# A change to a kernel

A Trainium2 kernel in raw Bass. Each change is traced through the code before it is run; then its result is given, and at the end why.

## The inputs

From the reference program:

~~~python
D_MODEL = 1024
BATCH = 1
SEQ = 512
DEPTH = 1
EPS = 1e-6
SGU_CHUNK = 128
SGU_GROUPS = 8
SGU_WIDTH = D_MODEL
SGU_GROUP_DIM = SGU_WIDTH // SGU_GROUPS
GLA_HEADS = 4
GLA_DK = D_MODEL // 2
GLA_DV = D_MODEL
GLA_HEAD_DK = GLA_DK // GLA_HEADS
GLA_HEAD_DV = GLA_DV // GLA_HEADS
GLA_LOWRANK = 16
GLA_GATE_NORMALIZER = 16.0
GLA_CHUNK = 64
D_FF = -(-(8 * D_MODEL) // (3 * 256)) * 256
IN_SIZES = (SGU_WIDTH, SGU_WIDTH, GLA_DK, GLA_DK, GLA_DV, GLA_DV, GLA_LOWRANK, D_MODEL, D_MODEL)
IN_COLS = 2 * SGU_WIDTH + 2 * GLA_DK + 2 * GLA_DV + GLA_LOWRANK + 2 * D_MODEL
kernel_name = "hybrid_gmlp_gla_gated_merge"
_drawn_inputs = setup_inputs
def setup_inputs(seed: int = 0) -> dict:
    key = jax.random.key(seed)
    ks = jax.random.split(key, 24)
    L = DEPTH
    nrm = jax.random.normal
    def dense(k, fan_in, fan_out):
        return nrm(k, (L, fan_in, fan_out), jnp.float32) * fan_in ** -0.5
    def gain(k, d):
        return 1.0 + 0.05 * nrm(k, (L, d), jnp.float32)
    return {
        "x": nrm(ks[0], (BATCH, SEQ, D_MODEL), jnp.float32),
        "norm1_w": gain(ks[1], D_MODEL),
        "w_in": dense(ks[2], D_MODEL, IN_COLS),
        "b_in": 0.02 * nrm(ks[3], (L, IN_COLS), jnp.float32),
        "sgu_ln_w": gain(ks[4], SGU_WIDTH),
        "sgu_ln_b": 0.02 * nrm(ks[5], (L, SGU_WIDTH), jnp.float32),
        "sgu_w": 0.5 * SGU_CHUNK ** -0.5 * nrm(ks[6], (L, SGU_GROUPS, SGU_CHUNK, SGU_CHUNK), jnp.float32),
        "sgu_b": 1.0 + 0.1 * nrm(ks[7], (L, SGU_GROUPS, SGU_CHUNK), jnp.float32),
        "w_gk2": dense(ks[8], GLA_LOWRANK, GLA_DK),
        "b_gk": 0.1 * nrm(ks[9], (L, GLA_DK), jnp.float32),
        "gla_norm_w": gain(ks[10], GLA_HEAD_DV),
        "w_branch_a": dense(ks[11], SGU_WIDTH, D_MODEL),
        "w_branch_b": dense(ks[12], GLA_DV, D_MODEL),
        "w_out": dense(ks[13], D_MODEL, D_MODEL),
        "norm2_w": gain(ks[14], D_MODEL),
        "w_ffn_gate": dense(ks[15], D_MODEL, D_FF),
        "w_ffn_up": dense(ks[16], D_MODEL, D_FF),
        "w_ffn_down": dense(ks[17], D_FF, D_MODEL),
        "final_norm_w": 1.0 + 0.05 * nrm(ks[18], (D_MODEL,), jnp.float32),
    }
def setup_inputs(seed=0):
    import zlib
    import numpy as np
    out = dict(_drawn_inputs(seed))
    spreads = {}
    factors = {'b_in': 3.514,
     'sgu_ln_w': 8.0,
     'sgu_ln_b': 38.011,
     'b_gk': 4.032,
     'gla_norm_w': 3.379,
     'sgu_b': 2.785,
     'norm2_w': 2.834}
    for name, (base, spread) in spreads.items():
        noise = np.random.default_rng([zlib.crc32(name.encode()), seed]).standard_normal(out[name].shape)
        drawn = base * np.exp(spread * noise) if base else spread * noise
        out[name] = __import__('jax').numpy.asarray(drawn.astype(out[name].dtype))
    for name, factor in factors.items():
        out[name] = (out[name] * factor).astype(out[name].dtype)
    return out
~~~

## The kernel

This version passes the check below. Parts that the changes do not touch are left out, as marked.

~~~python
from contextlib import ExitStack
import numpy as np
import concourse.bass as bass
from concourse import mybir
ALU = mybir.AluOpType
ACT = mybir.ActivationFunctionType
F32 = mybir.dt.float32
F32R = mybir.dt.float32r
BF16 = mybir.dt.bfloat16
U8 = mybir.dt.uint8
P = 128
SEQ = 512
D = 1024
TT = SEQ // P
KD = D // P
# ... lines 16 to 18 left out
CHUNK = 64
# ... lines 20 to 28 left out
HALF = 512
# ... lines 30 to 37 left out
PAIRS = FFN_IT - 1
HT = SEQ // 2
# ... lines 40 to 50 left out
LAST_FFN = MERGE_PAIRS + PAIRS
# ... lines 52 to 55 left out
MERGE_LOADS = ((MERGE_PAIRS + 1) // 2 * 16, MERGE_PAIRS // 2 * 16)
N_FORMED, N_HIGH, N_LOW = 11, 12, 9
A_FORMED, A_HIGH, A_LOW, A_REFILL, A_STORED = N_FORMED + 4, N_HIGH + 4, N_LOW + 4, 6, 64
K_QK, K_LR, K_R, K_U, K_GA, K_GB, K_BGK, K_GN, K_N1, K_N2, K_END = 0, 8, 9, 17, 25, 33, 41, 45, 47, 55, 63
# ... lines 60 to 65 stand in the diff
def build(nc, x, x_t, wstream, w_lr, cols, vbias, lnw, lnb, sgub, sgu_wt, w_gk2, ident_d, causal_d, finalw, out):
    with ExitStack() as ctx:
        def sb(name, kb, shape, dtype=F32):
            return nc.alloc_sbuf_tensor_at(name, shape, dtype, offset=BASE + int(kb * KB))
        def sem(name):
            return ctx.enter_context(nc.semaphore(name))
        def at(p, k, o=0):
            i, c = p
            return c * k + o if i is None else i * (2 * k) + (c * k + o)
# ... lines 75 to 90 stand in the diff
        mu2 = sb("mu2", 178, [P, 2 * HT])
        h = sb("h", 80, [P, TT, D])
        hn = sb("hn", 96, [P, 2, D])
        cq = sb("cq", 96, [P, 4, 2, HT])
        silp = sb("silp", 104, [P, 4, HT])
        fw = sb("fw", 108, [P, D])
        p1 = sb("p1", 108, [P, 2 * HT])
        u2 = sb("u2", 110, [P, 2 * HT])
        u3 = sb("u3", 205, [P, 2 * HT])
# ... lines 100 to 115 left out
        dq = [sb(f"dq{n}", kb, [P, 4, 2, HT]) for n, kb in enumerate((96, 112))]
        sum_raw = [sb(f"sum_raw{n}", 160 + 8 * n, [P, 4, HT]) for n in range(3)]
        sum_raw.append(sb("sum_raw3", 64, [P, KD, SEQ])[:, 0:4, HT:SEQ])
        raw_out = [sb(f"raw_out{s}", 120 + 16 * s, [P, BLK]) for s in range(2)]
# ... lines 120 to 134 stand in the diff
            return row_lo[name][:, :, :] if rows else op_lo[name][:, :, :, :]
        def weights_of(name, c, rows):
# ... lines 137 to 141 left out
        weighed_h = sb("weighed_h", 181, [P, HALF])
# ... lines 143 to 186 left out
        acc = ctx.enter_context(nc.psum_tensor("acc", [P, 8, HALF], F32))
        bank = [acc[:, b, :] for b in range(8)]
        chain = acc[:, 4:6, :].rearrange("p a (k n) -> p a k n", k=4)
# ... lines 190 to 195 stand in the diff
        xt_landed = [None] + [sem(f"xt_landed{q}") for q in range(1, 4)]
# ... lines 197 to 239 left out
        s_formed, op_high, s_low, plain_low = sem("s_formed"), sem("op_high"), sem("s_low"), sem("plain_low")
        osq_hi_ready, osq_lo_ready, ones_split = sem("osq_hi_ready"), sem("osq_lo_ready"), sem("ones_split")
        t_formed, t_high, t_low = sem("t_formed"), sem("t_high"), sem("t_low")
        product_done, taken, joined = sem("product_done"), sem("taken"), sem("joined")
        silp_ready, pair_ready = sem("silp_ready"), sem("pair_ready")
        first_ms_ready = sem("first_ms_ready")
        h0_low = sem("h0_low")
# ... lines 247 to 252 stand in the diff
            a1, a2 = act[:, KD * m:KD * m + 4, :], act[:, KD * m + 4:KD * m + 8, :]
# ... lines 254 to 261 left out
        def _(sp):
# ... lines 263 to 278 left out
            def pair_weights(src, c):
                for hf, landed in enumerate((k1_landed[c], k2_landed[c])):
                    ks = slice(4 * hf, 4 * hf + 4)
                    sp.dma_start(wp[c][:, :, ks, :], src.rearrange("a p (k n) -> p a k n", k=KD)[:, :, ks, :]
                                 ).then_inc(landed, 16)
# ... lines 284 to 289 left out
            for n in range(4):
                dst = mt_raw[n] if n < 3 else mt4
# ... lines 292 to 325 left out
            def sum_back(p, n):
                m = (p - LAST_FFN) // 2
                dst = sum_raw[n][:, :, :].rearrange("p k t -> p (k t)") if n < 3 else sum_raw[n]
# ... lines 329 to 528 left out
        def _(a):
# ... lines 530 to 546 left out
            def split_turned(t):
                for hf in range(2):
                    a.wait_ge(turned_w, 2 * t + hf + 1)
                    ks, ts = slice(4 * hf, 4 * hf + 4), slice(t * P, (t + 1) * P)
# ... lines 551 to 670 left out
                a.wait_ge(ms_done, i + 1)
                a.activation(rs[:, :], bank[2][:, :], ACT.Sqrt, bias=eps).then_inc(osd_ready, 1)
# ... lines 673 to 680 stand in the diff
                a.activation(high_of(name, rows), weights_of(name, c, rows), ACT.Copy).then_inc(op_high, 1)
# ... lines 682 to 685 left out
            def a22_high(c, n, rows=False):
                plain_high("A22", c, k2_landed, n, rows)
            def s_high(name, src, formed, rows=False):
                a.wait_ge(s_formed, formed)
                if rows:
                    src = row_diff if name == "S3" else row_chain
# ... lines 692 to 708 left out
            a.activation(xt_hi[:, 0:4, HT:SEQ], mt4[:, :, :], ACT.Copy).then_inc(t_high, 1)
            def gates_of(p):
                a.wait_ge(joined, 5 * p)
# ... lines 712 to 736 left out
            def refill_t(p, n, src):
# ... lines 738 to 742 left out
                a.activation(mt_hi[n][:, :, :] if n < 3 else xt_hi[:, 0:4, HT:SEQ], src, ACT.Copy).then_inc(t_high, 1)
            def merged_high(u):
# ... lines 745 to 747 left out
                ts = slice(2 * u, 2 * u + 2)
                a.activation(mg_hi[:, ts, :], sg_a[:, ts, :], ACT.Copy).then_inc(mg_hi_ready, 1)
# ... lines 750 to 752 left out
            def merge_pair(p):
                c = (p - 1) % 2
                n, nn = (p + 1) // 2 * 16, (p + 2) // 2 * 16
# ... lines 756 to 772 left out
                a.wait_ge(product_done, 7 * p - 4)
# ... lines 774 to 780 stand in the diff
                    a.wait_ge(s_formed, 4 * p - 4)
# ... lines 782 to 803 left out
            a.wait_ge(joined, 5 * MERGE_PAIRS)
# ... lines 805 to 859 left out
            def pair_silu(p):
                a.wait_ge(joined, at(p, 5))
                a.wait_ge(taken, at(p, 2))
                a.activation(silp[:, :, :], cq[:, :, 0, :], ACT.Silu).then_inc(silp_ready, 1)
            def take_p1(p, first=False):
                a.wait_ge(product_done, at(p, 7, 1 - 7))
                if not first:
                    a.wait_ge(joined, at(p, 5, 1 - 10))
                a.activation(p1[:, :], bank[0][:, :], ACT.Copy).then_inc(taken, 1)
            def take_c11(p, first=False):
# ... lines 870 to 872 left out
                a.activation(cq[:, 0, :, :], bank[0][:, :].rearrange("p (g t) -> p g t", g=2), ACT.Copy).then_inc(taken, 1)
            def act_high(m, s):
                a.activation(ah[s][:, :, :], act[:, K_PLAIN + 2 * m:K_PLAIN + 2 * m + 2, :], ACT.Copy).then_inc(ah_ready, 1)
            def pair(p, c, n, nn, first=False, renewed=None, q=None):
                n, nn = n + MERGE_LOADS[c], nn + MERGE_LOADS[1 - c]
                rows = renewed is not None
                if not first:
                    a.wait_ge(product_done, at(p, 7, -7))
                    s_high("S2", chain, at(p, 4, 3 - 4))
                take_p1(p, first)
                if renewed is not None:
                    act_x(p[1], 1, renewed, slice(0, 4), slice(0, HT))
                if not first:
                    pair_silu((p[0], p[1] - 1))
                a.wait_ge(product_done, at(p, 7, 2 - 7))
                a22_high(c, n)
# ... lines 889 to 895 stand in the diff
                take_c11(p, first)
                if renewed is not None:
# ... lines 898 to 902 left out
                s_high("S3", diff, at(p, 4, 2), rows)
                a12_high(1 - c, nn, rows)
                if q is not None and q < PAIRS:
# ... lines 906 to 914 left out
            def act_x(p, product, m, ks, ts):
                a.wait_ge(product_done, 7 * p + product - 7)
                k = KD * m + ks.start
                a.activation(xt_hi[:, ks, ts], act[:, k:k + 4, ts], ACT.Copy).then_inc(refill_high, 1)
            def act_t(p, n):
                a.wait_ge(sum_landed[n], 16 * ((p - LAST_FFN) // 2 + 1))
                a.wait_ge(product_done, 7 * p + (2, 3, 4, 6)[n] - 7)
                dst = tb_hi[n][:, :, :] if n < 3 else xt_hi[:, 0:4, HT:SEQ]
                a.activation(dst, sum_raw[n][:, :, :], ACT.Copy).then_inc(t_high, 1)
            def down_c11(p):
# ... lines 925 to 931 left out
                a.activation(dq[(p - LAST_FFN - 1) % 2][:, 0, :, :], bank[0][:, :].rearrange("p (g t) -> p g t", g=2), ACT.Copy).then_inc(taken, 1)
            def down_pair(p):
                c, m = p % 2, (p - LAST_FFN - 1) // 2
                n, nn = loads(p), loads(p + 1)
# ... lines 936 to 952 left out
                if last:
                    act_high(1, 1)
                    a.wait_ge(plain_low, 3 * LAST_PAIR)
                    down_high(B_DOWN, 0, s_formed, 4 * LAST_PAIR)
# ... lines 957 to 963 stand in the diff
                down_c11(p)
# ... lines 965 to 968 left out
                if not last:
                    a.wait_ge(product_done, 7 * p - 1)
                    s_high("S1", chain, 4 * p + 1, True)
                    s_high("S3", diff, 4 * p + 2, True)
                    a12_high(1 - c, nn, True)
            pair((None, MERGE_PAIRS + 1), 0, 16, 16, first=True)
# ... lines 975 to 983 left out
            a.wait_ge(joined, 5 * LAST_PAIR)
# ... lines 985 to 988 left out
            for t in range(TT):
                a.wait_ge(acc_done, 24 + 2 * t + 1)
                a.activation(sq_junk2[:, 0:HALF], bank[2 * t][:, :], ACT.Square, accum_out=ms[:, t:t + 1]).then_inc(sq_sum, 1)
# ... lines 992 to 995 left out
                a.activation(sq_junk2[:, HALF:D], bank[2 * t + 1][:, :], ACT.Square, accum_out=second_sum[:, t:t + 1]).then_inc(sq_sum, 1)
# ... lines 997 to 1004 left out
        def _(v):
# ... lines 1006 to 1023 left out
            def low_turned(t):
                for hf in range(2):
                    v.wait_ge(xt_hi_ready, 4 + 2 * t + hf + 1)
                    ks, ts = slice(4 * hf, 4 * hf + 4), slice(t * P, (t + 1) * P)
# ... lines 1028 to 1070 left out
            x11, x12 = xw[:, 0:4, 0:HT], xw[:, 0:4, HT:SEQ]
            x21, x22 = xw[:, 4:8, 0:HT], xw[:, 4:8, HT:SEQ]
# ... lines 1073 to 1199 left out
                v.tensor_tensor(ch, df, weights_of("A22", c, rows), ALU.add).then_inc(s_formed, 1)
# ... lines 1201 to 1219 left out
            v.wait_ge(s_low, 1)
# ... lines 1221 to 1223 left out
            v.wait_ge(s_low, 2)
# ... lines 1225 to 1251 left out
            def t_low_of(m, n):
                src = rt[m][n][:, :, :] if n < 2 else quarters((ya, yb)[m])[3 - n if n == 2 else 0]
                hi = mt_hi[n][:, :, :] if n < 3 else xt_hi[:, 0:4, HT:SEQ]
# ... lines 1255 to 1268 stand in the diff
            def merge_c22(p):
# ... lines 1270 to 1273 left out
                v.wait_ge(joined, 5 * p - 3)
# ... lines 1275 to 1281 stand in the diff
            def merged_sum(u):
                v.wait_ge(branch_taken, 4 + u + 1)
                ts = slice(2 * u, 2 * u + 2)
                v.tensor_tensor(sg_a[:, ts, :], sg_a[:, ts, :], sg_b[:, ts, :], ALU.add).then_inc(msum_ready, 1)
# ... lines 1286 to 1289 left out
            def merged_low(u):
# ... lines 1291 to 1293 left out
                ts = slice(2 * u, 2 * u + 2)
                v.tensor_tensor(mg_lo[:, ts, :], sg_a[:, ts, :], mg_hi[:, ts, :], ALU.subtract).then_inc(mg_ready, 1)
            def merge_pair(p):
                c, nn = (p - 1) % 2, (p + 2) // 2 * 16
# ... lines 1298 to 1306 left out
                if p > 1:
                    s_low_of("S2", chain, 7 * p - 2)
                    v.wait_ge(s_low, 4 * p - 1)
# ... lines 1310 to 1382 left out
            def ffn_t_low(n, dst, high):
                v.wait_ge(t_high, N_HIGH + n + 1)
                v.tensor_tensor(dst, tf[n][:, :, :], high, ALU.subtract).then_inc(t_low, 1)
# ... lines 1386 to 1392 left out
            v.wait_ge(s_low, 4 * MERGE_PAIRS + 1)
# ... lines 1394 to 1399 left out
            ffn_t_low(1, tb_lo[1][:, :, :], tb_hi[1][:, :, :])
# ... lines 1401 to 1403 left out
            s_low_of("S2", chain, 7 * MERGE_PAIRS + 3)
            v.wait_ge(s_low, 4 * MERGE_PAIRS + 2)
            form_s4(0)
            ffn_t_low(2, tb_lo[2][:, :, :], tb_hi[2][:, :, :])
            s_low_of("S3", diff, 7 * MERGE_PAIRS + 4)
# ... lines 1409 to 1422 stand in the diff
            def join_c22(p, first=False):
                if not first:
# ... lines 1425 to 1433 stand in the diff
            def act_low(m, s):
# ... lines 1435 to 1437 left out
            def act_sums(q):
                m = (q - FIRST_SUMS) // 2
                x11, x12, x21, x22 = act_quarters(m)
                t1, t2, t3, t4 = (act_sum[k][:, :, :] for k in SUM_TILES[m])
                if q == FIRST_SUMS:
                    v.wait_ge(pair_ready, 3)
                    v.tensor_tensor(t1, x12, x11, ALU.subtract).then_inc(t_formed, 1)
                    v.wait_ge(t_formed, A_FORMED + 1)
                    v.tensor_tensor(t2, x22, t1, ALU.subtract).then_inc(t_formed, 1)
                if q == FIRST_SUMS + 1:
                    v.wait_ge(t_formed, A_FORMED + 2)
                    v.wait_ge(t_stored, A_STORED + 32)
                    v.tensor_tensor(t3, x22, x12, ALU.subtract).then_inc(t_formed, 1)
                    v.tensor_tensor(t4, x21, t2, ALU.subtract).then_inc(t_formed, 1)
                if q == FIRST_SUMS + 2:
                    v.wait_ge(pair_ready, 7)
                    v.wait_ge(t_stored, A_STORED + 64)
                    v.tensor_tensor(t1, x12, x11, ALU.subtract).then_inc(t_formed, 1)
                    v.tensor_tensor(t3, x22, x12, ALU.subtract).then_inc(t_formed, 1)
                if q == FIRST_SUMS + 3:
                    v.wait_ge(t_formed, A_FORMED + 5)
                    v.wait_ge(t_stored, A_STORED + 64 + 32)
                    v.tensor_tensor(t2, x22, t1, ALU.subtract).then_inc(t_formed, 1)
                    v.wait_ge(t_formed, A_FORMED + 7)
                    v.tensor_tensor(t4, x21, t2, ALU.subtract).then_inc(t_formed, 1)
            def act_t_low_of(m, n):
                v.wait_ge(t_high, A_HIGH + 4 * m + n + 1)
                v.tensor_tensor(tb_lo[n][:, :, :], sum_raw[n][:, :, :], tb_hi[n][:, :, :], ALU.subtract).then_inc(t_low, 1)
            def pair(p, c, nn, first=False, q=None):
                nn, rows = nn + MERGE_LOADS[1 - c], q == PAIRS
                if not first:
                    form_s2(c)
                    join_c12((p[0], p[1] - 1))
# ... lines 1471 to 1479 stand in the diff
                if not first:
                    join_u3(p)
                join_c22(p, first)
# ... lines 1483 to 1485 left out
                if q == PAIRS:
# ... lines 1487 to 1493 stand in the diff
                v.wait_ge(s_low, at(p, 4, 1))
            def down_c22(p):
# ... lines 1496 to 1501 left out
                v.wait_ge(joined, 5 * p - 3)
                down_quarter(p, 3, 2, u3)
            def down_quarter(p, n, b, u):
                v.tensor_tensor(dq[(p - LAST_FFN - 1) % 2][:, n, :, :], bank[b][:, :].rearrange("p (g t) -> p g t", g=2),
# ... lines 1506 to 1512 stand in the diff
            def down_pair(p):
# ... lines 1514 to 1526 left out
                v.wait_ge(s_low, 4 * p - 1)
# ... lines 1528 to 1532 left out
                else:
                    v.wait_ge(s_low, 4 * p)
# ... lines 1535 to 1587 left out
        def _(pe):
# ... lines 1589 to 1605 left out
            def block_N(s, lh, ll, first, last, before=None, between=None, pause=False, resumed=False):
                wh, wl = wn(w_hi, s), wn(w_lo, s)
                for t in range(TT):
                    if before is not None:
                        before(t)
                    for hf in range(2):
                        cs = slice(hf * HALF, (hf + 1) * HALF)
                        for k in range(2):
                            ts = slice(t * P, (t + 1) * P)
                            dst = bank[2 * t + hf][:, :]
                            pe.matmul(dst, lh[:, k, ts], wh[:, k, cs], start=(first and k == 0), stop=False, skip_group_check=resumed)
                            pe.matmul(dst, lh[:, k, ts], wl[:, k, cs], start=False, stop=False, skip_group_check=resumed)
                            mm = pe.matmul(dst, ll[:, k, ts], wh[:, k, cs], start=False, stop=((last or pause) and k == 1),
                                           skip_group_check=resumed)
# ... lines 1620 to 1660 left out
            for k in range(2):
                mm = first_products(1, k, xw_hi, w_lo)
# ... lines 1663 to 1677 left out
            for k in range(KD):
                pe.matmul(bank[4][:, :], lr_w[:, k, :], xt_hi[:, k, :], start=(k == 0), stop=False)
                mm = pe.matmul(bank[4][:, :], lr_w[:, k, :], xt_lo[:, k, :], start=False, stop=(k == KD - 1))
# ... lines 1681 to 1700 left out
            for i in range(HEADS):
# ... lines 1702 to 1705 left out
                def mix(q):
                    w = swt[:, bass.ds(i * 2 + q, 1), :].rearrange("p a t -> p (a t)")
                    for n in range(TT):
                        mm = pe.matmul(bank[4 - q][:, n * P:(n + 1) * P], vns[:, n, q * P:(q + 1) * P], w,
# ... lines 1710 to 1718 left out
                for t in range(TT):
                    mm = pe.transpose(bank[4][:, t * P:(t + 1) * P], rest[:, 2 * t:2 * t + 2, :].rearrange("p c t -> p (c t)"),
                                      ident[:, :])
                mm.then_inc(kend_turned, 1)
                for n in range(NCH):
                    r0 = (n % 2) * CHUNK
                    mm = pe.matmul(bank[5][r0:r0 + CHUNK, n * CHUNK:(n + 1) * CHUNK], cum[:, n, :], expb[:, n, :],
                                   start=True, stop=True)
                for t in range(TT):
                    mm = pe.matmul(bank[5][0:CHUNK, t * P + CHUNK:(t + 1) * P], kx[:, t, :], expb[:, 2 * t + 1, :],
# ... lines 1729 to 1738 left out
                for q in range(2):
                    qs = slice(q * P, (q + 1) * P)
                    for t in range(TT):
                        ts = slice(t * P, (t + 1) * P)
                        mm = pe.matmul(bank[6 + q][:, ts], vst[:, t, qs], sct[:, t, :],
                                       start=(t == 0), stop=(t == 0), skip_group_check=True)
                        if t > 0:
                            if q == 0:
                                pe.wait_ge(state_ready, i * 3 + t)
                            mm = pe.matmul(bank[6 + q][:, ts], state[:, t - 1, qs],
                                           expb[:, 2 * t:2 * t + 2, :].rearrange("p c t -> p (c t)"),
                                           start=False, stop=True, skip_group_check=True)
                    mm.then_inc(o_done, 1)
# ... lines 1752 to 1763 left out
            for j in range(2):
                arrived(B_MERGE + j)
                for t in range(2):
# ... lines 1767 to 1770 left out
                        pe.wait_ge(osd_ready, HEADS)
# ... lines 1772 to 1793 stand in the diff
                pe.wait_ge(plain_low, 3 * p - 2)
# ... lines 1795 to 1798 left out
                if renewed is not None:
                    pe.wait_ge(refill_low, 3 * renewed + 1)
                product("A11", x11, 0, True)
                pe.wait_ge(s_low, 4 * p - 3)
# ... lines 1803 to 1805 left out
                else:
                    pe.wait_ge(joined, 5 * p - 5)
# ... lines 1808 to 1826 stand in the diff
                    pe.wait_ge(refill_low, 3 * renewed + 2)
                product("A12", x21, 0, False)
                pe.wait_ge(plain_low, 3 * p)
                pe.wait_ge(joined, 5 * p - 3)
                if p == 1:
# ... lines 1832 to 1838 stand in the diff
                    pe.wait_ge(refill_low, 3 * renewed + 3)
                product("S4", x22, 2, False)
            for p in range(1, MERGE_PAIRS + 1):
                merge_pair(p)
            for j in range(4):
# ... lines 1844 to 1846 left out
                def quarters_taken(t):
                    if j == 0 and t == 0:
                        pe.wait_ge(taken, 2 * MERGE_PAIRS)
                    if j == 0 and t == 1:
                        pe.wait_ge(joined, 5 * MERGE_PAIRS)
# ... lines 1852 to 1860 left out
            wh, wl = wk(w_hi, 0), wk(w_lo, 0)
# ... lines 1862 to 1888 left out
            for t in range(2):
                for k in range(KD):
                    for w in (wh, wl):
                        pe.matmul(bank[t][:, s1], w[:, k, t * P:(t + 1) * P], xt_hi[:, k, s1],
                                  start=(k == 0 and w is wh), stop=False)
            pe.wait_ge(xt_ready, 4 + 6)
            for t in range(2):
                for k in range(KD):
                    mm = pe.matmul(bank[t][:, s1], wh[:, k, t * P:(t + 1) * P], xt_lo[:, k, s1], start=False, stop=(k == KD - 1))
# ... lines 1898 to 1904 stand in the diff
                if first:
# ... lines 1906 to 1908 left out
                product("A11", x11, 0, True)
                pe.wait_ge(s_low, p * 4 + (1 - 4))
                if first:
                    pe.wait_ge(t_low, N_LOW + 1)
                    pe.wait_ge(act_ready, 1)
                else:
                    pe.wait_ge(joined, p * 5 - 5)
                product("S1", t1, 2, True)
                pe.wait_ge(s_low, p * 4 + ((2 if first else 3) - 4))
# ... lines 1918 to 1929 stand in the diff
                pe.wait_ge(plain_low, p * 3)
# ... lines 1931 to 1937 stand in the diff
            pair(MERGE_PAIRS + 1, True)
            with pe.Fori(MERGE_PAIRS + 2, LAST_FFN + 1) as p:
                pair(p)
            def down_product(name, x, b, start):
                wh, wl = row_hi[name], row_lo[name]
                for t in range(2):
# ... lines 1944 to 1953 stand in the diff
                m = (p - LAST_FFN - 1) // 2
# ... lines 1955 to 1960 left out
                down_product("A11", x11, 0, True)
                pe.wait_ge(s_low, 4 * p - 3)
                pe.wait_ge(joined, 5 * p - 5)
                if renewed:
                    pe.wait_ge(t_low, A_LOW + 2 * m + 1)
                down_product("S1", t1, 2, True)
# ... lines 1967 to 1977 stand in the diff
                    pe.wait_ge(refill_low, A_REFILL + 5 * m + 3)
                down_product("A12", x21, 0, False)
                pe.wait_ge(plain_low, 3 * p)
# ... lines 1981 to 1987 stand in the diff
                    pe.wait_ge(refill_low, A_REFILL + 5 * m + 5)
                down_product("S4", x22, 2, False)
            for p in range(LAST_FFN + 1, LAST_PAIR + 1):
                down_pair(p)
            def down(m, s, first=False, last=False, pause=False):
                arrived(m + B_DOWN)
                pe.wait_ge(al_ready, m + 1)
                def free(t):
                    if first and t == 0:
                        pe.wait_ge(taken, 2 * LAST_PAIR)
                    if first and t == 1:
                        pe.wait_ge(joined, 5 * LAST_PAIR)
# ... lines 2000 to 2016 left out
        at = [slice(None)] * a.ndim
        at[axis] = slice(32 * c, 32 * c + LOWRANK)
# ... lines 2019 to 2067 left out
~~~

## The check

Each version is built for the chip and then run in the instruction-level simulator with its race detector on. The run must end, and the outputs must be finite and agree with the reference within bounds. A version can fail by a data race, a semaphore race, a deadlock, NaN or inf, wrong values, a read of memory that it has not written, or a refusal by the build. The simulator fills memory that was never written with NaN and refuses most reads of bytes that still belong to an earlier tile. The race detector takes semaphore waits and drains, with what follows from them, as order. Queue order serves between TensorE's matmuls and transposes, except in the row-tile case below; on another engine it does not order a compute instruction's write after an earlier compute instruction's read, whatever the distance. It also counts as data races, when nothing orders them, two engines on one PSUM bank and 32-partition quadrant, reads included; two matmuls from different row tiles of one tiling mode into one bank and quadrant; and two Pool instructions in which different Q7 cores both read or both write the same 16 partitions, the cores being counted from each operand's start partition. A wait on an engine's compute instruction covers its earlier compute instructions. Most reads of SBUF or PSUM bytes last written under another tensor's name are refused, padding included.

## Change 1, to the kernel above

~~~diff
--- before.py
+++ after.py
@@ -60,6 +60,7 @@
 SUM_TILES = (20, 18, 16, 18), (18, 20, 20, 18)
 SUM_ORDER = (0, 1, 2, 3), (0, 2, 1, 3)
 FIRST_SUMS = 6
+JOINS = 3
 WARM_UP = 10
 KB = 1024
 BASE = 16512
@@ -75,16 +76,16 @@
         raw = [sb(f"raw{s}", 8 * s, [P, BLK]) for s in range(2)]
         w_hi = [sb(f"w_hi{s}", 16 + 8 * s, [P, BLK], F32R) for s in range(2)]
         w_lo = [sb(f"w_lo{s}", 32 + 8 * s, [P, BLK], F32R) for s in range(2)]
-        xt_hi = sb("xt_hi", 48, [P, KD, SEQ], F32R)
-        xt_lo = sb("xt_lo", 64, [P, KD, SEQ], F32R)
+        xt = sb("xt", 48, [P, 2, KD, SEQ], F32R)
+        xt_hi, xt_lo = xt[:, 0, :, :], xt[:, 1, :, :]
         xw = sb("xw", 96, [P, KD, SEQ])
         xw_hi = sb("xw_hi", 144, [P, KD, SEQ], F32R)
         xw_lo = sb("xw_lo", 160, [P, KD, SEQ], F32R)
         rms_row = sb("rms_row", 176, [P, SEQ])
         vgs = sb("vgs", 80, [P, 2, TT, D])
         mt_raw = [sb(f"mt_raw{n}", 84 + 8 * n, [P, 4, HT]) for n in range(3)]
-        mt_hi = [sb(f"mt_hi{n}", 80 + 8 * n, [P, 4, HT], F32R) for n in range(3)]
-        mt_lo = [sb(f"mt_lo{n}", 84 + 8 * n, [P, 4, HT], F32R) for n in range(3)]
+        mt = [sb(f"mt{n}", 80 + 8 * n, [P, 2, 4, HT], F32R) for n in range(3)]
+        mt_hi, mt_lo = ([t[:, part, :, :] for t in mt] for part in range(2))
         mt4 = sb("mt4", 104, [P, 4, HT])
         mcq = sb("mcq", 104, [P, 4, 2, HT])
         mp1 = sb("mp1", 176, [P, 2 * HT])
@@ -120,15 +121,15 @@
         raw_ffn = [sb(f"raw_ffn{s}", 181 + 8 * s, [P, BLK]) for s in range(2)]
         hx = sb("hx", 140, [P, KD, SEQ])
         tf = [sb(f"tf{n}", 124 + 4 * n, [P, 4, HT]) for n in range(4)]
-        tb_hi = [sb(f"tb_hi{n}", 156 + 8 * n, [P, 4, HT], F32R) for n in range(3)]
-        tb_lo = [sb(f"tb_lo{n}", 160 + 8 * n, [P, 4, HT], F32R) for n in range(3)]
+        tb = [sb(f"tb{n}", 156 + 8 * n, [P, 2, 4, HT], F32R) for n in range(3)]
+        tb_hi, tb_lo = ([t[:, part, :, :] for t in tb] for part in range(2))
         wp = [sb(f"wp{c}", 16 * c, [P, 2, KD, 2 * P]) for c in range(2)]
         SLOT = {"A11": 181, "S1": 189, "A22": 189, "S2": 197, "S4": 197, "S3": 32, "A12": 40}
         op_hi = {n: sb(f"{n}_hi", kb, [P, 2, 4, P], F32R) for n, kb in SLOT.items()}
         op_lo = {n: sb(f"{n}_lo", kb + 4, [P, 2, 4, P], F32R) for n, kb in SLOT.items()}
         wd = [sb(f"wd{c}", 16 * c, [P, KD, HALF]) for c in range(2)]
-        row_hi = {n: sb(f"{n}_row_hi", kb, [P, 4, HT], F32R) for n, kb in SLOT.items()}
-        row_lo = {n: sb(f"{n}_row_lo", kb + 4, [P, 4, HT], F32R) for n, kb in SLOT.items()}
+        row = {n: sb(f"{n}_row", kb, [P, 2, 4, HT], F32R) for n, kb in SLOT.items()}
+        row_hi, row_lo = ({n: t[:, part, :, :] for n, t in row.items()} for part in range(2))
         def high_of(name, rows):
             return row_hi[name][:, :, :] if rows else op_hi[name][:, :, :, :]
         def low_of(name, rows):
@@ -190,6 +191,13 @@
         diff = acc[:, 6:8, :].rearrange("p a (k n) -> p a k n", k=4)
         row_chain = acc[:, 4:6, :].rearrange("p a (k n) -> p (a k) n", k=2)
         row_diff = acc[:, 6:8, :].rearrange("p a (k n) -> p (a k) n", k=2)
+        def high_sums(banks):
+            return acc[:, banks, 0:HT]
+        def low_sums(banks):
+            return acc[:, banks, HT:HALF]
+        def halves_of(t):
+            return t[:, :].rearrange("p (a t) -> p a t", a=2)
+        LAST_ROW, SECOND_SUM = slice(3, 0, -2), slice(6, 8)
         raw_landed = [sem(f"raw_landed{s}") for s in range(2)]
         hi_ready, lo_ready, block_used = sem("hi_ready"), sem("lo_ready"), sem("block_used")
         x_landed = [sem(f"x_landed{t}") for t in range(TT)]
@@ -247,6 +255,7 @@
         sum_landed = [sem(f"sum_landed{n}") for n in range(4)]
         h_added = sem("h_added")
         vector_scaled, scalar_scaled, y_stored = sem("vector_scaled"), sem("scalar_scaled"), sem("y_stored")
+        part_joined = sem("part_joined")
         tile_paused, residual_in, last_weighed = sem("tile_paused"), sem("residual_in"), sem("last_weighed")
         block = ctx.enter_context(nc.Block())
         def act_quarters(m):
@@ -673,8 +682,10 @@
             a.wait_ge(t_loaded, 64)
             for n in range(3):
                 a.activation(mt_hi[n][:, :, :], mt_raw[n][:, :, :], ACT.Copy).then_inc(t_high, 1)
-            def a21_copy(c, landed, rows=False):
+            def a21_copy(c, landed, rows=False, u2=None):
                 a.wait_ge(k1_landed[c], landed)
+                if u2 is not None:
+                    a.wait_ge(joined, u2)
                 a.activation(row_diff if rows else diff, weights_of("A21", c, rows), ACT.Copy).then_inc(a21_copied, 1)
             def plain_high(name, c, landed, n, rows):
                 a.wait_ge(landed[c], n)
@@ -774,7 +785,7 @@
                 s_high("S4", chain, 4 * p)
                 if p < MERGE_PAIRS:
                     a.wait_ge(s_low, 3 if p == 1 else 4 * p - 3)
-                    a21_copy(1 - c, nn)
+                    a21_copy(1 - c, nn, u2=5 * p - 4)
                     a11_high(1 - c, nn)
                 else:
                     a.wait_ge(plain_low, 3 * p - 3)
@@ -889,7 +900,7 @@
                 a.wait_ge(product_done, at(p, 7, 3 - 7))
                 s_high("S4", chain, at(p, 4))
                 a.wait_ge(s_low, at(p, 4, 1 - 4))
-                a21_copy(1 - c, nn, rows)
+                a21_copy(1 - c, nn, rows, None if first else at(p, 5, 1 - 5))
                 a11_high(1 - c, nn, rows)
                 if renewed is not None:
                     act_t(p[1], 0)
@@ -957,7 +968,7 @@
                     down_high(B_DOWN + 1, 1, s_formed, 4 * LAST_PAIR)
                 else:
                     a.wait_ge(s_low, 4 * p - 3)
-                    a21_copy(1 - c, nn, True)
+                    a21_copy(1 - c, nn, True, 5 * p - 4)
                     a11_high(1 - c, nn, True)
                 if ends:
                     act_t(p, 0)
@@ -1255,14 +1266,18 @@
                 lo = mt_lo[n][:, :, :] if n < 3 else xt_lo[:, 0:4, HT:SEQ]
                 v.wait_ge(t_high, 4 * m + 4 + n + 1)
                 v.tensor_tensor(lo, src, hi, ALU.subtract).then_inc(t_low, 1)
+            def join_wide(dst, banks, other, joins):
+                v.tensor_tensor(dst, low_sums(banks), other, ALU.add).then_inc(part_joined, 1)
+                v.wait_ge(part_joined, joins)
+                return v.tensor_tensor(dst, high_sums(banks), dst, ALU.add)
             def merge_u2(p):
                 v.wait_ge(product_done, 7 * p - 4)
                 v.wait_ge(taken, 2 * p - 1)
-                v.tensor_tensor(mu2[:, :], bank[1][:, :], mp1[:, :], ALU.add).then_inc(joined, 1)
+                join_wide(halves_of(mu2), SECOND_SUM, halves_of(mp1), JOINS * p + (1 - JOINS)).then_inc(joined, 1)
             def merge_u3(p):
                 v.wait_ge(product_done, 7 * p - 3)
                 v.wait_ge(joined, 5 * p - 4)
-                v.tensor_tensor(u3[:, :], bank[3][:, :], mu2[:, :], ALU.add).then_inc(joined, 1)
+                join_wide(halves_of(u3), LAST_ROW, halves_of(mu2), JOINS * p + (2 - JOINS)).then_inc(joined, 1)
             def merge_quarter(n, b, u):
                 return v.tensor_tensor(mcq[:, n, :, :], bank[b][:, :].rearrange("p (g t) -> p g t", g=2),
                                        u[:, :].rearrange("p (g t) -> p g t", g=2), ALU.add)
@@ -1275,7 +1290,7 @@
                 merge_quarter(3, 2, u3).then_inc(joined, 1)
             def merge_c21(p):
                 v.wait_ge(product_done, 7 * p - 1)
-                merge_quarter(2, 3, mu2).then_inc(joined, 1)
+                join_wide(mcq[:, 2, :, :], LAST_ROW, halves_of(mu2), JOINS * p).then_inc(joined, 1)
             def merge_c12(p):
                 v.wait_ge(product_done, 7 * p)
                 merge_quarter(1, 2, mu2).then_inc(joined, 1)
@@ -1409,14 +1424,20 @@
             v.wait_ge(t_formed, N_FORMED + 2)
             v.tensor_tensor(tf[3][:, :, :], b21, tf[1][:, :, :], ALU.subtract).then_inc(t_formed, 1)
             ffn_t_low(3, xt_lo[:, 0:4, HT:SEQ], xt_hi[:, 0:4, HT:SEQ])
-            def join_u2(p):
+            def join_u2(p, first=False):
                 v.wait_ge(product_done, at(p, 7, 3 - 7))
                 v.wait_ge(taken, at(p, 2, -1))
-                v.tensor_tensor(u2[:, :], bank[1][:, :], p1[:, :], ALU.add).then_inc(joined, 1)
-            def join_u3(p):
+                if first:
+                    v.tensor_tensor(u2[:, :], bank[1][:, :], p1[:, :], ALU.add).then_inc(joined, 1)
+                else:
+                    join_wide(halves_of(u2), SECOND_SUM, halves_of(p1), at(p, JOINS, 1 - 2 * JOINS)).then_inc(joined, 1)
+            def join_u3(p, first=False):
                 v.wait_ge(product_done, at(p, 7, 4 - 7))
                 v.wait_ge(joined, at(p, 5, 1 - 5))
-                v.tensor_tensor(u3[:, :], bank[3][:, :], u2[:, :], ALU.add).then_inc(joined, 1)
+                if first:
+                    v.tensor_tensor(u3[:, :], bank[3][:, :], u2[:, :], ALU.add).then_inc(joined, 1)
+                else:
+                    join_wide(halves_of(u3), LAST_ROW, halves_of(u2), at(p, JOINS, 2 - 2 * JOINS)).then_inc(joined, 1)
             def quarter(n, b, u):
                 return v.tensor_tensor(cq[:, n, :, :], bank[b][:, :].rearrange("p (g t) -> p g t", g=2),
                                        u[:, :].rearrange("p (g t) -> p g t", g=2), ALU.add)
@@ -1425,9 +1446,12 @@
                     v.wait_ge(pair_ready, at((p[0], p[1] - MERGE_PAIRS), 1, -1))
                 v.wait_ge(joined, at(p, 5, 2 - 5))
                 quarter(3, 2, u3).then_inc(joined, 1)
-            def join_c21(p):
+            def join_c21(p, first=False):
                 v.wait_ge(product_done, at(p, 7, 6 - 7))
-                quarter(2, 3, u2).then_inc(joined, 1)
+                if first:
+                    quarter(2, 3, u2).then_inc(joined, 1)
+                else:
+                    join_wide(cq[:, 2, :, :], LAST_ROW, halves_of(u2), at(p, JOINS, 3 - 2 * JOINS)).then_inc(joined, 1)
             def join_c12(p):
                 v.wait_ge(product_done, at(p, 7))
                 quarter(1, 2, u2).then_inc(joined, 1)
@@ -1471,9 +1495,9 @@
                     s_low_of("S2", chain, at(p, 7, 5 - 7))
                     v.wait_ge(s_low, at(p, 4, 3 - 4))
                     form_s4(c)
-                join_u2(p)
+                join_u2(p, first)
                 if first:
-                    join_u3(p)
+                    join_u3(p, True)
                 s_low_of("S4", chain, at(p, 7))
                 v.wait_ge(s_low, at(p, 4))
                 form_s1(1 - c, nn, at(p, 1, 1), rows)
@@ -1487,7 +1511,7 @@
                     act_t_low_of(0, 1)
                 elif q is not None:
                     act_sums(q)
-                join_c21(p)
+                join_c21(p, first)
                 s_low_of("S1", chain, at(p, 7, 2), rows)
                 if q != PAIRS:
                     s_low_of("S3", diff, at(p, 7, 3), rows)
@@ -1506,7 +1530,7 @@
                                 u[:, :].rearrange("p (g t) -> p g t", g=2), ALU.add).then_inc(joined, 1)
             def down_c21(p):
                 v.wait_ge(product_done, 7 * p - 1)
-                down_quarter(p, 2, 3, u2)
+                join_wide(dq[(p - LAST_FFN - 1) % 2][:, 2, :, :], LAST_ROW, halves_of(u2), JOINS * (p - 1)).then_inc(joined, 1)
             def down_c12(p):
                 v.wait_ge(product_done, 7 * p)
                 down_quarter(p, 1, 2, u2)
@@ -1772,22 +1796,30 @@
                     if n == 3:
                         pe.wait_ge(ya_ready, KD)
                     tile_T(bank[n][:, :], wk(w_hi, j), wk(w_lo, j), t, xt_hi, xt_lo).then_inc(tile_done, 1)
-            x11 = (xt_hi[:, 0:4, 0:HT], xt_lo[:, 0:4, 0:HT])
-            x21 = (xt_hi[:, 4:8, 0:HT], xt_lo[:, 4:8, 0:HT])
-            x22 = (xt_hi[:, 4:8, HT:SEQ], xt_lo[:, 4:8, HT:SEQ])
-            t4 = (xt_hi[:, 0:4, HT:SEQ], xt_lo[:, 0:4, HT:SEQ])
+            x11, x21 = xt[:, :, 0:4, 0:HT], xt[:, :, 4:8, 0:HT]
+            x22, t4 = xt[:, :, 4:8, HT:SEQ], xt[:, :, 0:4, HT:SEQ]
             def product(name, x, b, start):
                 wh, wl = op_hi[name], op_lo[name]
                 for g in range(2):
                     dst = bank[b][:, g * HT:(g + 1) * HT]
                     for k in range(4):
-                        pe.matmul(dst, wh[:, g, k, :], x[0][:, k, :], start=(start and g == 0 and k == 0), stop=False,
+                        pe.matmul(dst, wh[:, g, k, :], x[:, 0, k, :], start=(start and g == 0 and k == 0), stop=False,
                                   skip_group_check=True)
-                        pe.matmul(dst, wh[:, g, k, :], x[1][:, k, :], start=False, stop=False, skip_group_check=True)
-                        mm = pe.matmul(dst, wl[:, g, k, :], x[0][:, k, :], start=False, stop=(k == 3),
+                        pe.matmul(dst, wh[:, g, k, :], x[:, 1, k, :], start=False, stop=False, skip_group_check=True)
+                        mm = pe.matmul(dst, wl[:, g, k, :], x[:, 0, k, :], start=False, stop=(k == 3),
                                        skip_group_check=True)
                 mm.then_inc(product_done, 1)
-            mt1, mt2, mt3 = ((mt_hi[n], mt_lo[n]) for n in range(3))
+            def wide_product(name, x, banks, start):
+                wh, wl = op_hi[name], op_lo[name]
+                for g in range(2):
+                    both = halves_of(bank[banks[g]])
+                    for k in range(4):
+                        pe.matmul(both, wh[:, g, k, :], x[:, :, k, :], start=(start and k == 0), stop=False,
+                                  skip_group_check=True)
+                        mm = pe.matmul(both[:, 0, :], wl[:, g, k, :], x[:, 0, k, :], start=False, stop=(k == 3),
+                                       skip_group_check=True)
+                mm.then_inc(product_done, 1)
+            mt1, mt2, mt3 = (t[:, :, :, :] for t in mt)
             def merge_pair(p):
                 renewed = {4: 0, 6: 1}.get(p)
                 pe.wait_ge(op_high, 7 * p - 6)
@@ -1808,19 +1840,19 @@
                 if renewed is not None:
                     pe.wait_ge(t_low, 4 * renewed + 2)
                 product("S1", mt1, 2, True)
-                pe.wait_ge(s_low, 4 * p + ((2 if p == 1 else 3) - 4))
+                pe.wait_ge(s_low, 4 * p - 1)
                 if p == 1:
                     pe.wait_ge(first_t_low, 2)
                 if renewed is not None:
                     pe.wait_ge(t_low, 4 * renewed + 3)
-                product("S2", mt2, 1, True)
+                wide_product("S2", mt2, (6, 7), True)
                 pe.wait_ge(s_low, 4 * p - 1)
                 if p == 1:
                     pe.wait_ge(first_t_low, 3)
                     pe.wait_ge(tile_free, 4 + 28)
                 if renewed is not None:
                     pe.wait_ge(t_low, 4 * renewed + 4)
-                product("S3", mt3, 3, True)
+                wide_product("S3", mt3, (3, 1), True)
                 pe.wait_ge(plain_low, 3 * p - 1)
                 pe.wait_ge(taken, 2 * p - 1)
                 if renewed is not None:
@@ -1832,7 +1864,7 @@
                     pe.wait_ge(t_low, 1)
                 if renewed is not None:
                     pe.wait_ge(t_low, 4 * renewed + 5)
-                product("A22", t4, 3, False)
+                wide_product("A22", t4, (3, 1), False)
                 pe.wait_ge(s_low, 4 * p)
                 pe.wait_ge(joined, 5 * p - 2)
                 if renewed is not None:
@@ -1898,7 +1930,7 @@
                 mm.then_inc(gate_done, 1)
             for t in range(2):
                 tile_T(bank[2 + t][:, s1], wk(w_hi, 1), wk(w_lo, 1), t, xt_hi, xt_lo, s1).then_inc(up_done, 1)
-            t1, t2, t3 = ((tb_hi[n], tb_lo[n]) for n in range(3))
+            t1, t2, t3 = (t[:, :, :, :] for t in tb)
             def pair(p, first=False):
                 pe.wait_ge(op_high, p * 7 + (1 - 7))
                 pe.wait_ge(plain_low, p * 3 + (1 - 3))
@@ -1918,12 +1950,18 @@
                 if first:
                     pe.wait_ge(t_low, N_LOW + 2)
                     pe.wait_ge(sil_ready, 2)
-                product("S2", t2, 1, True)
+                if first:
+                    product("S2", t2, 1, True)
+                else:
+                    wide_product("S2", t2, (6, 7), True)
                 pe.wait_ge(s_low, p * 4 + (3 - 4))
                 if first:
                     pe.wait_ge(t_low, N_LOW + 3)
                     pe.wait_ge(act_ready, 2)
-                product("S3", t3, 3, True)
+                if first:
+                    product("S3", t3, 3, True)
+                else:
+                    wide_product("S3", t3, (3, 1), True)
                 pe.wait_ge(plain_low, p * 3 - 1)
                 pe.wait_ge(taken, p * 2 - 1)
                 product("A12", x21, 0, False)
@@ -1931,7 +1969,10 @@
                 pe.wait_ge(joined, p * 5 + (2 - 5))
                 if first:
                     pe.wait_ge(t_low, N_LOW + 4)
-                product("A22", t4, 3, False)
+                if first:
+                    product("A22", t4, 3, False)
+                else:
+                    wide_product("A22", t4, (3, 1), False)
                 pe.wait_ge(s_low, p * 4)
                 pe.wait_ge(joined, p * 5 + (3 - 5))
                 product("S4", x22, 2, False)
@@ -1944,10 +1985,20 @@
                     dst = bank[b][:, t * HT:(t + 1) * HT]
                     ts = slice(t * P, (t + 1) * P)
                     for k in range(4):
-                        pe.matmul(dst, x[0][:, k, ts], wh[:, k, :], start=(start and t == 0 and k == 0), stop=False,
+                        pe.matmul(dst, x[:, 0, k, ts], wh[:, k, :], start=(start and t == 0 and k == 0), stop=False,
                                   skip_group_check=True)
-                        pe.matmul(dst, x[0][:, k, ts], wl[:, k, :], start=False, stop=False, skip_group_check=True)
-                        mm = pe.matmul(dst, x[1][:, k, ts], wh[:, k, :], start=False, stop=(k == 3),
+                        pe.matmul(dst, x[:, 0, k, ts], wl[:, k, :], start=False, stop=False, skip_group_check=True)
+                        mm = pe.matmul(dst, x[:, 1, k, ts], wh[:, k, :], start=False, stop=(k == 3),
+                                       skip_group_check=True)
+                mm.then_inc(product_done, 1)
+            def wide_down_product(name, x, banks, start):
+                for t in range(2):
+                    both = halves_of(bank[banks[t]])
+                    ts = slice(t * P, (t + 1) * P)
+                    for k in range(4):
+                        pe.matmul(both, x[:, 0, k, ts], row[name][:, :, k, :], start=(start and k == 0), stop=False,
+                                  skip_group_check=True)
+                        mm = pe.matmul(both[:, 0, :], x[:, 1, k, ts], row_hi[name][:, k, :], start=False, stop=(k == 3),
                                        skip_group_check=True)
                 mm.then_inc(product_done, 1)
             def down_pair(p):
@@ -1967,11 +2018,11 @@
                 pe.wait_ge(s_low, 4 * p - 1)
                 if renewed:
                     pe.wait_ge(t_low, A_LOW + 2 * m + 2)
-                down_product("S2", t2, 1, True)
+                wide_down_product("S2", t2, (6, 7), True)
                 pe.wait_ge(s_low, 4 * p - 1)
                 if renewed:
                     pe.wait_ge(refill_low, A_REFILL + 5 * m + 2)
-                down_product("S3", t3, 3, True)
+                wide_down_product("S3", t3, (3, 1), True)
                 pe.wait_ge(plain_low, 3 * p - 1)
                 pe.wait_ge(taken, 2 * p - 1)
                 if renewed:
@@ -1981,7 +2032,7 @@
                 pe.wait_ge(joined, 5 * p - 3)
                 if renewed:
                     pe.wait_ge(refill_low, A_REFILL + 5 * m + 4)
-                down_product("A22", t4, 3, False)
+                wide_down_product("A22", t4, (3, 1), False)
                 pe.wait_ge(s_low, 4 * p)
                 pe.wait_ge(joined, 5 * p - 2)
                 if renewed:
~~~

### Trace

1. Hunks in order:
   - `JOINS = 3` is added.
   - `xt`, `mt`, `tb` and `row` merge the hi and lo tiles into one name each.
   - `high_sums`, `low_sums`, `halves_of`, `LAST_ROW` (banks 3, 1) and `SECOND_SUM` (banks 6, 7) are added.
   - Semaphore `part_joined` is added.
   - `a21_copy` gains a wait on `joined`, at three call sites.
   - `join_wide` now serves u2, u3 and c21 in the merge, FFN and down phases; the first FFN pair keeps the narrow form.
   - On PE, `wide_product` and `wide_down_product` put S2 in banks (6, 7) and S3 and A22 in banks (3, 1). The merge S2 wait becomes `4 * p - 1`.

2. Do the merged tiles keep their addresses? `mt0` starts at 80 KB with 2*4*256*4 = 8 KiB, so part 0 is at 80 and part 1 at 84, as before. `xt` has parts at 48 and 64. `tb0` has 156 and 160. `row` has kb and kb+4. All writers go through `mt_hi`, `tb_lo`, `row_hi` and the like, now views of the one name that is read. The generators are unpacked at once, so `part` is bound correctly. No space grows. Closed.

3. Is the arithmetic of `wide_product` right? For g=0, `both` is bank 6 as [P, 2, 256]. The moving operand `x[:, :, k, :]` is hi then lo, 512 columns, one bank. Left half: wh·hi, plus wl·hi from the second matmul; right half: wh·lo. `start` is set at k=0 for each g, and each g has its own bank, so no other group's bits are cleared. A22 uses start=False onto S3's bits, which are set in both halves. In `wide_down_product` the roles swap and the same three terms appear. The right half never receives stop=True; the Trainium skill says `last_mm` has no effect, and `skip_group_check=True` is set.

4. Are the `join_wide` operands legal? The first add takes one PSUM input (`low_sums`) and one SBUF input. The second takes `high_sums` and `dst`, after a wait on `part_joined`. There is one PSUM operand each, as the PSUM page requires. `slice(3, 0, -2)` names banks 3 then 1, matching g=0 and g=1. Its negative bank step is a build risk that no printed line decides.

5. Do the `part_joined` numbers follow? Merge p=1 gives 1, 2, 3; p=2 gives 4, 5, 6; the end is 3*MERGE_PAIRS. The first FFN pair adds none. At p = MERGE_PAIRS+2, `at(p, 3, -5)` = 3*MERGE_PAIRS+1, which is the next count. Down c21 waits 3*(p-1), the third of its pair. In the loop, `at` gives i*6 + c*3 - 5, two pairs per trip. Consistent.

6. Can S2 in banks 6 and 7 meet `diff`? Before: the S3 operand in `diff` is last read by its low pass. For p=1 the third `s_low` is that pass, which explains the new 4p-1; for p>1 S3's low is 4p-2. After: `a21_copy` overwrites `diff` for the next pair and now waits for `joined` 5p-4, which is u2 of pair p. That add follows product 7p-4. In the FFN pair, the vector queue forms S4 and joins u2 before `form_s1`, which needs the copy, so no cycle appears there. The first FFN pair passes None because its S2 stays in bank 1. Closed on the printed lines.

7. Can S3 in banks 3 and 1 meet earlier readers inside the pair loops? S3 of pair p follows S1, which waits `joined` 5p-5 for p>1, covering c21 of the previous pair. u3 is read before A22, which waits 5p-3. c21 is read after product 7p-1; S4 writes bank 2 and the next A11 writes bank 0. No overlap occurs between consecutive pairs.

8. What happens after the last pair of a phase? Formerly bank 1's last reader was u2, count 5p-4, and S4's wait for `joined, 5 * p - 2` covered it. Now c21 also reads bank 1 through `LAST_ROW`, and its count is 5p-1. S4's wait does not cover that.

9. Who writes bank 1 next? After the merge pairs, PE runs `for j in range(4)` with `quarters_taken(t)`: t=0 waits only `taken, 2 * MERGE_PAIRS`, and t=1 waits `joined, 5 * MERGE_PAIRS`. `block_N` writes `bank[2 * t + hf]`, so t=0 covers banks 0 and 1, and t=1 covers banks 2 and 3. That split matched the old layout: bank 0 was freed by `taken`, bank 1 long free, banks 2 and 3 freed by `joined`. The call in this j loop is left out, but the per-tile guard fits `block_N`'s `before`.

10. Does `taken` 2p imply c21? `merge_c11` is a ScalarE copy of bank 0, after A12. c21 is a VectorE pair of adds after A22. ScalarE's printed lines before that copy wait for nothing past u2, so `taken` says nothing of c21. PE's S4 comes after A22 on its own queue, but c21 can still be reading bank 1 while S4 runs and when t=0 starts. Could operand readiness order it? `merged_low(0)` or a block's low split could sit after c21 on the vector queue; those places are left out. The separate `joined` wait at t=1 suggests the operands alone were not relied on.

11. The down phase repeats the shape: `free(0)` waits `taken, 2 * LAST_PAIR` and `free(1)` waits `joined, 5 * LAST_PAIR`. `down_c21(LAST_PAIR)` reads banks 3 and 1. `al_ready` and `arrived` are the other waits, and their positions in the last pair are not printed. The same gap stands twice.

12. Weighing: the layout, sums, counts and `diff` reuse hold. The move of the last row's second half into bank 1 lengthens that bank's life to c21, while both phase exits still release banks 0 and 1 by `taken` alone. The PSUM page calls a TensorE write with a VectorE read of one bank and quadrant a collision, and the detector needs an ordering wait. The forecast is a data race on bank 1 at the merge exit, with some doubt from unseen operand waits.

Verdict before the run: it fails with a data race (chance of passing: 36 in 100).

### Result

The version failed with a data race.

~~~text
PsumBankConflict: PSUM bank conflict (core 0): PE WRITE(acc) and the earlier DVE READ(acc) both use PSUM bank 1, partitions 0-31, and nothing orders them: the earlier instruction is DVE instruction #322 and engine PE is only synchronized with DVE instructions through #321.
Prior Instruction I-2551 : DVE TensorTensor wait:S[product_done]>=48 out=[dt.float32@mcq_68_set+1024:[[2048, 128], [1, 512]]] in=[dt.float32@acc_set+1792:[[4096, 128], [-1024, 2], [1, 256]], dt.float32@mu2_70_set:[[512, 128], [1, 512]]] op=AluOpType.add  update:S[part_joined]++1
Current Instruction I-5755 :  PE Matmult out=[dt.float32@acc_set+512:[[4096, 128], [1, 512]]] in=[dt.float32r@w_hi0_51_set+512:[[2048, 128], [1, 512]], dt.float32r@mg_hi_89_set:[[4096, 128], [1, 128]]] start_tensor_calc=True stop_tensor_calc=False tile_size=(128, 128) tile_position=(0, 0) 
~~~

## Trying a fix

Step 9 found this fault, and step 11 its twin. The DVE read after `product_done` 48 is `join_wide` of the seventh `merge_c21`; the PE write at `acc` offset 512 is `bank[1]`. Both exits need c21's `joined` count, five per pair minus one, at t=0.

~~~diff
--- before.py
+++ after.py
@@ -1880,4 +1880,5 @@
                     if j == 0 and t == 0:
                         pe.wait_ge(taken, 2 * MERGE_PAIRS)
+                        pe.wait_ge(joined, 5 * MERGE_PAIRS - 1)
                     if j == 0 and t == 1:
                         pe.wait_ge(joined, 5 * MERGE_PAIRS)
@@ -2047,4 +2048,5 @@
                     if first and t == 0:
                         pe.wait_ge(taken, 2 * LAST_PAIR)
+                        pe.wait_ge(joined, 5 * LAST_PAIR - 1)
                     if first and t == 1:
                         pe.wait_ge(joined, 5 * LAST_PAIR)
~~~

The five joins of a pair are u2, u3, c22, c21 and c12, so the new counts cover both adds of c21 before tile 0 writes bank 1. The c21 join needs earlier products, and tile 1 already waits for one join more, so a deadlock is unlikely. No space is added. The remaining risk is a second fault in the wide products or their joins that the stop at the merge exit hid. Chance of passing: 82 in 100.

The patched version passed the check.

The pass shows that the merge exit is now ordered, with the wide products and joins kept; the patched version was not run on a chip. The patch cures the fault. Each guard stands before the whole of tile 0, so the writes to bank 0, which `taken` already frees, now wait for c21 too, and that overlap is given up. The count at the down exit follows from the printed joins, but that the exit needs the wait is not shown: the lines that raise `al_ready` in the last pair are left out and might already give the order, and no run tested that wait alone.

## Why change 1 failed

Two engines on one PSUM bank and quadrant must be ordered, whatever columns they touch; the check counts it, and the Trainium skill's PSUM page states it. Before the change the last join to read bank 1 was u2, which S4's `joined` wait covered, so tile 0 needed no join of its own. That page measures wrong data and an error when such accesses overlap, so a chip is exposed too; how often they would overlap is not run.

The trace in hindsight. The forecast was right. Steps 8 to 10 decided it, and they hold: c21's count lies past what S4 waits for, and t=0 waits `taken` alone. Step 10 left open whether operand waits in left-out lines give the order; the message settles that they do not. Step 4's doubt over the negative bank step is settled for this build: the message prints [-1024, 2]. Step 6 leaned partly on left-out ScalarE and `form_s1` lines; the patched version keeps S2 in banks (6, 7) and the `a21_copy` waits, and passed. Step 11's second gap at the down exit was never reported by a run, since the first version stopped at the merge exit and the patched version waits at both.

To carry over. When a change moves part of an accumulation into another PSUM bank, recount that bank's last reader and compare it with every later writer's wait, above all the per-bank guards where the next phase begins.
